# A change to a kernel

A Trainium2 kernel in raw Bass. Each change is traced through the code before it is run; then its result is given, and at the end why.

## The inputs

From the reference program:

~~~python
D_MODEL = 1024
BATCH = 1
SEQ = 512
DEPTH = 2
DEC_BATCH = 8
DEC_SEQ = 8
PAST_LEN = 4096
PAGE_SIZE = 128
N_EVEN = (DEPTH + 1) // 2
N_ODD = DEPTH // 2
HALF = D_MODEL // 2
MLSTM_HEADS = 4
MLSTM_HD = HALF // MLSTM_HEADS
RWKV_HD = 64
RWKV_HEADS = HALF // RWKV_HD
RWKV_W_LORA = 64
RWKV_A_LORA = 64
RWKV_G_LORA = 128
GLA_HEADS = 4
GLA_DK = HALF // 2 // GLA_HEADS
GLA_DV = HALF // GLA_HEADS
GLA_QK = GLA_HEADS * GLA_DK
GLA_GATE_RANK = 16
GLA_TAU = 16.0
S5_CH = HALF
S5_GROUP = 16
S5_GROUPS = S5_CH // S5_GROUP
S5_P = 64
D_FF = ((8 * D_MODEL // 3 + 255) // 256) * 256
CONV_W = 3
CHUNK = 64
EPS = 1e-6
RWKV_LN_EPS = 64e-5
M_INIT = -1e30
MLSTM_COLS = 4 * HALF + 2 * MLSTM_HEADS
RWKV_COLS = 3 * HALF + RWKV_W_LORA + RWKV_A_LORA + RWKV_G_LORA
EVEN_COLS = MLSTM_COLS + RWKV_COLS
GLA_COLS = 2 * GLA_QK + 2 * HALF + GLA_GATE_RANK
ODD_COLS = GLA_COLS + S5_CH
kernel_name = 'hybrid_mlstm_rwkv7_gla_s5_step'
~~~

The reference program's inputs, by name, type and shape:

~~~text
x_prompt: float32 [1, 512, 1024]
x_sample: float32 [8, 8, 1024]
state_mlstm_C: float32 [1, 8, 4, 128, 128]
state_mlstm_n: float32 [1, 8, 4, 128]
state_mlstm_m: float32 [1, 8, 4]
state_rwkv_S: float32 [1, 8, 8, 64, 64]
state_rwkv_shift: float32 [1, 8, 1792]
state_gla_S: float32 [1, 8, 4, 64, 128]
state_s5_re: float32 [1, 8, 32, 64]
state_s5_im: float32 [1, 8, 32, 64]
state_ffn_conv: float32 [2, 8, 2, 5632]
norm_mix: float32 [2, 1024]
norm_ffn: float32 [2, 1024]
norm_final: float32 [1024]
e_w_in: float32 [1, 1024, 3848]
e_b_if: float32 [1, 8]
e_mu: float32 [1, 1792]
e_w0: float32 [1, 512]
e_w_up: float32 [1, 64, 512]
e_a0: float32 [1, 512]
e_a_up: float32 [1, 64, 512]
e_g_up: float32 [1, 128, 512]
e_k_k: float32 [1, 512]
e_k_a: float32 [1, 512]
e_r_k: float32 [1, 512]
e_ln_m_g: float32 [1, 512]
e_ln_r_g: float32 [1, 512]
e_ln_r_b: float32 [1, 512]
e_w_out: float32 [1, 1024, 1024]
o_w_in: float32 [1, 1024, 2064]
o_a_up: float32 [1, 16, 256]
o_a_b: float32 [1, 256]
o_ln_g: float32 [1, 512]
o_lam_re: float32 [1, 32, 64]
o_lam_im: float32 [1, 32, 64]
o_log_step: float32 [1, 32]
o_b_re: float32 [1, 32, 64, 16]
o_b_im: float32 [1, 32, 64, 16]
o_c_re: float32 [1, 32, 16, 64]
o_c_im: float32 [1, 32, 16, 64]
o_d: float32 [1, 512]
o_w_glu: float32 [1, 512, 512]
o_w_out: float32 [1, 1024, 1024]
f_w_up: float32 [2, 1024, 5632]
f_conv_w: float32 [2, 3, 5632]
f_conv_b: float32 [2, 5632]
f_w_down: float32 [2, 2816, 1024]
~~~

## The kernel

This version passes the check below. Parts that the changes do not touch are left out, as marked.

~~~python
from contextlib import ExitStack
import numpy as np
import concourse.bass as bass
from concourse import mybir
from concourse.alu_op_type import AluOpType as ALU
F32 = mybir.dt.float32
ACT = mybir.ActivationFunctionType
AX = mybir.AxisListType
P = 128
D_MODEL, SEQ, DEC_BATCH, DEC_SEQ = 1024, 512, 8, 8
HALF = D_MODEL // 2
NSAMP = DEC_BATCH * DEC_SEQ
T = SEQ + NSAMP
TH = T // 2
KT = D_MODEL // P
D_FF = ((8 * D_MODEL // 3 + 255) // 256) * 256
FT = D_FF // P
# ... lines 18 to 21 left out
L = 128
LR = 64
NCH = SEQ // L
NCR = SEQ // LR
SG, SC, SP = 32, 16, 64
BL = 8
NB = T // BL
NBP = SEQ // BL
GRANK, GLA_TAU = 16, 16.0
# ... lines 31 to 37 left out
E_TILES = 30
O_TILES = 16
ADDS = ("e_out", "down0", "o_out", "down1")
# ... lines 41 to 46 stand in the diff
                  ("o_in", O_TILES), ("o_out", 8), ("ffn1", 2 * FT), ("down1", 8)):
    USE[_name] = _u
# ... lines 49 to 51 left out
for _name, _n in (("norm_mix", 16), ("norm_ffn", 16), ("norm_final", 8), ("mu", 14), ("w0", 4), ("a0", 4),
                  ("k_k", 4), ("k_a", 4), ("r_k", 4), ("ln_m_g", 4), ("ln_r_g", 4), ("ln_r_b", 4),
                  ("a_b", 2), ("o_ln_g", 4), ("o_d", 4), ("sgn", 1), ("b_if", 1)):
# ... lines 55 to 61 left out
for _name, _n in (("ident", 128), ("ones", 128), ("headones", 128), ("scan128", T), ("scan64", T),
                  ("mneg", 128), ("mneg_s", 64), ("gla", GLEV * 128), ("gla_s", 4 * 64),
                  ("rk", 5 * 64), ("rk_s", 5 * 64), ("seq", 8), ("idpair", 64), ("sel", 4 * 128)):
# ... lines 65 to 79 left out
    s, tt = i[:, None], i[None]
# ... lines 81 to 99 left out
class Chain:
    def __init__(self, eng, sem):
        self.eng, self.sem, self.n, self.i, self.per = eng, sem, 0, None, 0
    def __call__(self, ins):
        ins.then_inc(self.sem, 1)
        self.n += 1
        if self.i is None:
# ... lines 107 to 116 stand in the diff
    ctx = ExitStack()
# ... lines 118 to 123 stand in the diff
            def __init__(self):
                self.made = {}
            def __call__(self, name):
                if name not in self.made:
                    self.made[name] = sem(name)
# ... lines 129 to 137 stand in the diff
        ext = sb("ext", P, 2, 2 + SEQ + 10 * DEC_BATCH)
# ... lines 139 to 154 stand in the diff
            return v.rearrange(f"p ({' '.join(names)}) -> p {' '.join(names)}", **dict(zip(names[1:], shape[1:])))
# ... lines 156 to 161 left out
        ident, ones, headones = c_("ident", 128), c_("ones", 128), c_("headones", 128)
        sel = c_("sel", 512, 4).rearrange("p (h n) -> p h n", h=4)
        seqmask = c_("seq", 8)
        def tt(eng, out, a, b, op):
            return eng.tensor_tensor(out, a, b, op)
        def stt(out, a, s, b, op0, op1):
            return nc.vector.scalar_tensor_tensor(out=out, in0=a, scalar=s, in1=b, op0=op0, op1=op1)
        def bc(v, axis, n):
            v = v.unsqueeze(axis)
            shape = list(v.shape)
            shape[axis] = n
# ... lines 173 to 178 stand in the diff
        lora = at(W0, 2, 512)
        wif = at(W0 + 1024, KT, 36)
# ... lines 181 to 185 left out
        W2 = W1 + 8 * T
# ... lines 187 to 201 left out
        wlm = at(W4 + 128, 4, 8)
# ... lines 203 to 209 stand in the diff
        rkp = at(W1, 4, T)
# ... lines 211 to 214 left out
        PF = at(X0 + 1536, 2, 4, 64)
# ... lines 216 to 222 left out
        UVm = dring[:, 0:4096].rearrange("p (a q j n) -> p a q j n", a=2, q=4, j=8)
        actv = at(0, FT, T)
# ... lines 225 to 234 stand in the diff
        def all_free(eng, name, n):
            for s in range(2):
                eng.wait_ge(FREE[s], (USE[name] + n) // 2 + 1)
# ... lines 238 to 240 left out
        wad = at(10048, KT, GRANK)
# ... lines 242 to 263 left out
        ZZ = at(21504, 2, SG, NB)
# ... lines 265 to 268 left out
        gt = at(24064, SG, SC)
# ... lines 270 to 276 stand in the diff
        x0st = dring[:, 0:256].rearrange("p (g j) -> p g j", g=SG)
        x0sw = dring[:, 4352:4608].rearrange("p (g j) -> p g j", g=SG)
        SO = dring[:, 4608:4896].rearrange("p (g j) -> p g j", g=SG)
        st1 = dring[:, 4896:5152].rearrange("p (g j) -> p g j", g=SG)
        st2 = dring[:, 5152:5408].rearrange("p (g j) -> p g j", g=SG)
        tab = sqf[:, 0:768].rearrange("p (k g) -> p k g", g=SG)
        cur = sqf[:, 768:960].rearrange("p (a k g) -> p a k g", a=2, k=3)
# ... lines 284 to 292 left out
        def odd_sp(sp, stream, out):
# ... lines 294 to 297 left out
            sp.wait_ge(S("proj_done"), USE["o_in"] + O_TILES)
# ... lines 299 to 302 left out
            sp.dma_start(o["sG"], SSg).then_inc(S("sG_written"), 16)
            sp.wait_ge(S("ycat"), 12)
# ... lines 305 to 311 stand in the diff
                         up.rearrange("p a s b -> p a (s b)")).then_inc(S("u_scratched"), 16)
# ... lines 313 to 318 left out
            sp.wait_ge(S("s5_kc"), 8)
# ... lines 320 to 325 stand in the diff
            yv = y_scr.rearrange("(g c) t b -> t c g b", c=SC)
            for t in range(BL):
                sp.dma_start(yv[t], Yb[SC * t:SC * t + SC]).then_inc(S("y_scratched"), 16)
# ... lines 329 to 345 stand in the diff
            pool.wait_ge(S("s5_lam"), 1)
            neg = v_("sgn")
            chain(G.tensor_scalar(Gy[:, :, 0, :], BC4[:, 2], neg, -1.0, ALU.mult, ALU.mult))
            chain(G.tensor_scalar(gsw[:, 0], BC4[:, 3], neg, None, ALU.mult))
            for k in range(BL):
                g, sw, nsw = Gy[:, :, k, :], gsw[:, k % 2], gsw[:, (k + 1) % 2]
                r, i = bc(lr, 2, SC), bc(lis, 2, SC)
                chain(tt(G, Gy[:, :, k + 1, :], g, r, ALU.mult))
                chain(tt(G, gt, sw, i, ALU.mult))
                chain(tt(G, Gy[:, :, k + 1, :], Gy[:, :, k + 1, :], gt, ALU.subtract))
                chain(tt(G, nsw, sw, r, ALU.mult))
                chain(tt(G, gt, g, i, ALU.mult))
                tt(G, nsw, nsw, gt, ALU.add).then_inc(S("s5_g"), 1)
# ... lines 359 to 372 stand in the diff
                    last = mm(PP[2 + t][:, a, 0:TH], aup[:, t * P:(t + 1) * P], adown[:, a * TH:(a + 1) * TH])
# ... lines 374 to 377 left out
            for c in range(NCH + 1):
                n, c0 = (L, L * c) if c < NCH else (NSAMP, SEQ)
# ... lines 380 to 453 left out
            for b in range(8):
                if b >= 2:
                    pe.wait_ge(S("s5_zc"), b - 1)
                for e in range(4):
# ... lines 458 to 464 stand in the diff
                for e in range(4):
# ... lines 466 to 471 left out
            pe.wait_ge(S("glu_in"), 16)
            for m in range(4):
                for a in range(2):
                    for k in range(4):
# ... lines 476 to 485 stand in the diff
            evac("o_in", 2, 6, ACT.Copy, zo[:, 2:8, :])
            evac("o_in", 8, 4, ACT.Silu, zo[:, 8:12, :])
# ... lines 488 to 504 left out
            for c in range(NCH + 1):
                n, c0 = (L, L * c) if c < NCH else (NSAMP, SEQ)
# ... lines 507 to 516 left out
                act.sem_inc(S("hn_src"), 1)
# ... lines 518 to 524 stand in the diff
            A(t_c, t_c, ACT.Sin).then_inc(S("s5_trig"), 1)
            for b in range(8):
                act.wait_ge(S("s5_ft"), b + 1)
                A(FZT[:, 4 * b:4 * b + 4, :].rearrange("p a b -> p (a b)"), bank(b % 2), ACT.Copy).then_inc(
# ... lines 529 to 534 left out
            for b in range(8):
                act.wait_ge(S("s5_z"), b + 1)
                A(ZZ[:, 0, 4 * b:4 * b + 4, :].rearrange("p a b -> p (a b)"), bank(4 + b % 2)[:, 0:4 * NB],
                  ACT.Copy).then_inc(S("s5_zc"), 1)
            for b in range(8):
                act.wait_ge(S("s5_y"), b + 1)
                A(Yb[:, 4 * b:4 * b + 4, :].rearrange("p a b -> p (a b)"), bank(6 + b % 2)[:, 0:4 * NB],
                  ACT.Copy).then_inc(S("s5_yc"), 1)
# ... lines 543 to 545 left out
# ... lines 546 to 553 stand in the diff
                la, b_ = LA[:, t, :], BC[:, t, :]
                chain(stt(la, la, 0.0, b_, ALU.min, ALU.subtract))
# ... lines 556 to 626 left out
            for t in range(2):
# ... lines 628 to 630 left out
                tt(V, s4, s4, PP[t][:, :, :], ALU.add).then_inc(S("gs_st"), 1)
            head_norm("gn", zo[:, 0:4, :], LAX, GDV, mean=False)
            dve.wait_ge(S("sG_written"), 16)
            for h in range(4):
                stt(hT[:, h, :], zo[:, h, :], v_("o_ln_g", h), zo[:, 8 + h, :], ALU.mult,
                    ALU.mult).then_inc(S("ycat"), 1)
            dve.wait_ge(S("ycat"), 12)
# ... lines 638 to 644 stand in the diff
# ... lines 645 to 651 left out
                if shift:
# ... lines 653 to 659 stand in the diff
# ... lines 660 to 710 left out
            with dve.Fori(0, NBP // 2) as i:
                chain.loop(i, 8)
                for e in range(2):
                    z = ZZ[:, :, :, bass.ds(2 * i + e, 1)].rearrange("p k g a -> p k (g a)")
# ... lines 715 to 727 stand in the diff
# ... lines 728 to 731 left out
# ... lines 732 to 750 stand in the diff
                sp.dma_start(o[name], src).then_inc(S("out_written"), 16)
            sp.dma_start(cst[:], d["consts"]).then_inc(S("consts_in"), 16)
# ... lines 753 to 755 left out
            sp.dma_start(wif, d["w_if"]).then_inc(S("e_small_in"), 16)
# ... lines 757 to 773 left out
            sp.dma_start(o["sC"], Csf).then_inc(S("sC_written"), 16)
# ... lines 775 to 778 left out
            sp.wait_ge(S("rs_st"), 1)
# ... lines 780 to 786 stand in the diff
            if do_odd:
                odd_sp(sp, stream, out)
# ... lines 789 to 814 stand in the diff
                for k in range(KT):
                    pe.wait_ge(S("sq_ready"), 8 * n + k + 1)
# ... lines 817 to 844 stand in the diff
# ... lines 845 to 853 left out
            def mlstm():
# ... lines 855 to 870 left out
                for c in range(NCH + 1):
                    n, c0 = (L, L * c) if c < NCH else (NSAMP, SEQ)
# ... lines 873 to 928 left out
            def rwkv():
# ... lines 930 to 1088 left out
                for p in range(RP):
                    pe.wait_ge(S("rw_bonusc"), p + 1)
                    for a in range(2):
                        last = mm(PP[p][:, a, 0:TH], lora[:, 1, p * P:(p + 1) * P], zr[:, 13, a * TH:(a + 1) * TH])
# ... lines 1093 to 1118 stand in the diff
        def _(act):
            A = nc.scalar.activation
            chain = Chain(act, S("act_chain"))
            def norm(n):
                for k in range(KT):
                    if n == 0:
                        act.wait_ge(S("x_in"), 16 * KT)
                    else:
                        act.wait_ge(FREE[k % 2], USE[ADDS[n - 1]] // 2 + k // 2 + 2)
                    if 8 * n + k >= 2:
                        act.wait_ge(S("sq_used"), 8 * n + k - 1)
# ... lines 1130 to 1135 stand in the diff
                        act.wait_ge(S("proj_done"), 2 * i + (USE[name] + j0 + s + 1))
                        out = dst[:, bass.ds(2 * i + s, 1), :].rearrange("p a n -> p (a n)")
                        A(halves(out), pair(s), func, scale=scale).then_inc(FREE[s], 1)
            def to_ext(s, lead):
                e = ext[:, s, :]
                A(e[:, lead:lead + TH], PP[s][:, 0, 0:TH], ACT.Copy)
                A(e[:, lead + TH:lead + SEQ], PP[s][:, 1, 0:SEQ - TH], ACT.Copy)
                samp = e[:, lead + SEQ:lead + SEQ + (8 + lead) * 8].rearrange("p (j n) -> p j n", j=8)
                return A(samp[:, :, lead:lead + 8],
                         PP[s][:, 1, SEQ - TH:TH].rearrange("p (j n) -> p j n", j=8), ACT.Copy)
            def head_norm(nm, src, sqs, n, eps, mean=True):
                for h in range(4):
                    act.wait_ge(S("hn_xc" if mean else "hn_src"), HN[nm] + h + 1)
                    A(sqs[:, h, :], src[:, h, :], ACT.Square).then_inc(S("hn_sq"), 1)
                for h in range(4):
                    act.wait_ge(S("hn_var"), HN[nm] + h + 1)
# ... lines 1152 to 1165 stand in the diff
            chain(A(halves(r_f), PP[2][32:36, :, 0:TH], ACT.Identity, bias=v_("b_if", rows=4, r0=32)))
# ... lines 1167 to 1182 left out
            for c in range(NCH + 1):
                n, c0 = (L, L * c) if c < NCH else (NSAMP, SEQ)
# ... lines 1185 to 1231 left out
            for c in range(NCR + 1):
                if c >= 2:
                    act.wait_ge(S("rk_s"), c - 1)
                for q in range(2):
                    act.wait_ge(S("rk_tok"), 2 * c + q + 1)
                    A(tok[:, c % 2, 2 * q:2 * q + 2, :, :].rearrange("p a b c -> p (a b c)"), bank(4)[:, 0:384],
                      ACT.Copy).then_inc(S("rk_tokc"), 1)
# ... lines 1239 to 1242 left out
            r1_copy(NCR)
# ... lines 1244 to 1254 stand in the diff
        def _(dve):
            V = nc.vector
            chain = Chain(dve, S("dve_chain"))
            def norm(n, vname, k0, out=None):
                dve.wait_ge(S("rms_sqrt"), n + 1)
                chain(V.reciprocal(rstd[:, :], rstd[:, :]))
# ... lines 1261 to 1266 stand in the diff
                        dve.wait_ge(S("proj_done"), 2 * i + (USE[name] + s + 1))
                        x = xT[:, bass.ds(2 * i + s, 1), :].rearrange("p a n -> p (a n)")
                        tt(V, halves(x), pair(s), halves(x), ALU.add).then_inc(FREE[s], 1)
            def head_norm(nm, src, sqs, n, mean=True):
# ... lines 1271 to 1275 left out
                for h in range(4):
# ... lines 1277 to 1288 stand in the diff
                        samp = e[:, 2 + SEQ:2 + SEQ + 80].rearrange("p (j n) -> p j n", j=8)
                        par = convp[:, l, :].rearrange("p (t s k) -> p t s k", s=2, k=4)[
                            :, bass.ds(i, 1), s, :].rearrange("p a k -> p (a k)")
                        cin = convin.rearrange("p (t s) k -> p t s k", s=2)[:, bass.ds(i, 1), s, :].rearrange(
                            "p a k -> p (a k)").rearrange("p (j n) -> p j n", j=8)
                        cout = convout.rearrange("p (t s) k -> p t s k", s=2)[:, bass.ds(i, 1), s, :].rearrange(
                            "p a k -> p (a k)")
                        chain(V.tensor_copy(samp[:, :, 0:2], cin))
                        c = cv[:, s, :]
                        cs = c[:, SEQ:T].rearrange("p (j n) -> p j n", j=8)
                        V.tensor_scalar(c[:, 0:SEQ], e[:, 0:SEQ], par[:, 0:1], par[:, 3:4], ALU.mult, ALU.add)
                        chain(V.tensor_scalar(cs, samp[:, :, 0:8], par[:, 0:1], par[:, 3:4], ALU.mult, ALU.add))
                        for k in (1, 2):
                            stt(c[:, 0:SEQ], e[:, k:k + SEQ], par[:, k:k + 1], c[:, 0:SEQ], ALU.mult, ALU.add)
                            ins = stt(cs, samp[:, :, k:k + 8], par[:, k:k + 1], cs, ALU.mult, ALU.add)
                            if k == 1 or s == 0:
                                chain(ins)
                            else:
                                ins.then_inc(S("gate_conv"), 1)
                        V.tensor_copy(cout[:, 0:2], e[:, SEQ:SEQ + 2])
                        V.tensor_copy(cout[:, 2:18].rearrange("p (j n) -> p j n", j=8),
                                      samp[:, :, 8:10]).then_inc(S(f"ext_free{s}"), 1)
# ... lines 1311 to 1317 stand in the diff
                chain(V.tensor_tensor_scan(r_B, c_("scan128", T, 4), r_f, 0.0, ALU.mult, ALU.add))
                dve.wait_ge(S("e_small_in"), 80)
# ... lines 1320 to 1375 left out
            def mlstm():
# ... lines 1377 to 1386 left out
                for c in range(NCH + 1):
                    n, c0 = (L, L * c) if c < NCH else (NSAMP, SEQ)
# ... lines 1389 to 1475 left out
            def rwkv():
# ... lines 1477 to 1485 left out
                def level(c, k):
                    top = 5 if c < NCR else 2
                    for q in range(2):
# ... lines 1489 to 1494 left out
                        else:
                            dst = new[:, :, 1, :] if k < top else PF[:, c % 2, 2 * q:2 * q + 2, :]
# ... lines 1497 to 1537 left out
                for p in range(RP):
                    dve.wait_ge(S("rw_gate"), p + 1)
                    tt(V, halves(hT[:, 4 + p, :]), halves(yr[:, p, :]), pair(p), ALU.mult).then_inc(S("ycat"), 1)
            sq_tmp = sq
            for s in range(2):
                dve.sem_inc(FREE[s], 1)
            dve.wait_ge(S("vec_in"), 16)
# ... lines 1545 to 1562 stand in the diff
def _tiles(w):
# ... lines 1564 to 1569 left out
def host_arrays(x_prompt, x_sample, state_mlstm_C, state_mlstm_n, state_mlstm_m, state_rwkv_S, state_rwkv_shift,
# ... lines 1571 to 1585 left out
    wif = np.zeros((D_MODEL, 36), np.float32)
    wif[:, 0:4], wif[:, 32:36] = w[:, m4:m4 + 4], w[:, m4 + 4:m4 + 8]
    d["w_if"] = wif.reshape(KT, P, 36).transpose(1, 0, 2)
    d["w_down"] = np.concatenate([_tiles(a) for a in f_w_down])
# ... lines 1590 to 1661 left out
    return tuple(np.ascontiguousarray(a) for a in out)
~~~

## The check

Each version is built for the chip and then run in the instruction-level simulator with its race detector on. The run must end, and the outputs must be finite and agree with the reference within bounds. A version can fail by a data race, a semaphore race, a deadlock, NaN or inf, wrong values, a read of memory that it has not written, or a refusal by the build. The simulator fills memory that was never written with NaN and refuses most reads of bytes that still belong to an earlier tile. The race detector takes semaphore waits and drains, with what follows from them, as order. Queue order serves between TensorE's matmuls and transposes, except in the row-tile case below; on another engine it does not order a compute instruction's write after an earlier compute instruction's read, whatever the distance. It also counts as data races, when nothing orders them, two engines on one PSUM bank and 32-partition quadrant, reads included; two matmuls from different row tiles of one tiling mode into one bank and quadrant; and two Pool instructions in which different Q7 cores both read or both write the same 16 partitions, the cores being counted from each operand's start partition. A wait on an engine's compute instruction covers its earlier compute instructions. Most reads of SBUF or PSUM bytes last written under another tensor's name are refused, padding included.

## Change 1, to the kernel above

~~~diff
--- before.py
+++ after.py
@@ -41,6 +41,17 @@
 RUNS = {"e_in": (0, E_TILES), "e_out": (30, 8), "ffn0": (38, 2 * FT),
         "o_in": (38 + 2 * FT, O_TILES), "o_out": (54 + 2 * FT, 8), "ffn1": (62 + 2 * FT, 2 * FT)}
 W_TILES = 62 + 4 * FT
+DCH = ((0, 8), (8, 7), (15, 7))
+CHUNK0 = {}
+_u = 0
+for _name, _n in (("e_in", E_TILES), ("e_out", 8), ("ffn0", 2 * FT), ("down0", 24),
+                  ("o_in", O_TILES), ("o_out", 8), ("ffn1", 2 * FT), ("down1", 24)):
+    CHUNK0[_name] = _u
+    _u += _n
+SPLIT = {"e_in": 0, "e_out": 1, "ffn0": 2, "o_in": 3, "o_out": 4, "ffn1": 5}
+NEXT = {"e_in": "e_out", "e_out": "ffn0", "ffn0": "down0", "down0": "o_in", "o_in": "o_out", "o_out": "ffn1",
+        "ffn1": "down1", "down1": None}
+AHEAD = FT - KT
 USE = {}
 _u = 0
 for _name, _n in (("e_in", E_TILES), ("e_out", 8), ("ffn0", 2 * FT), ("down0", 8),
@@ -107,10 +118,12 @@
             self.eng.wait_ge(self.sem, self.n)
         else:
             self.eng.wait_ge(self.sem, self.i * self.per + self.n)
-    def loop(self, i, per):
+    def loop(self, i, per, first=0):
         self.i, self.per, self.start = i, per, self.n
+        self.n -= per * first
+        self.first = first
     def end_loop(self, times):
-        assert self.n - self.start == self.per, (self.n - self.start, self.per)
+        assert self.n + self.per * self.first - self.start == self.per, (self.n - self.start, self.per)
         self.n = self.start + self.per * times
         self.i = None
 def program(nc, d, o, stages):
@@ -118,6 +131,10 @@
     with ctx:
         def sb(name, *shape):
             return ctx.enter_context(nc.sbuf_tensor(name, list(shape), F32))
+        def both(name, *shape):
+            with nc.sbuf_tensor(name + "_r", list(shape), mybir.dt.float32r) as rounded:
+                pass
+            return sb(name, *shape), rounded
         def sem(name):
             return ctx.enter_context(nc.semaphore(name))
         class Sems:
@@ -129,9 +146,9 @@
                 return self.made[name]
         S = Sems()
         xT = sb("xT", P, KT, T)
-        hT = sb("hT", P, KT, T)
+        hT, hT_r = both("hT", P, KT, T)
         w_ring = sb("w_ring", P, 2, KT * P)
-        down_ring = sb("down_ring", P, 2, FT * P)
+        dual, dual_r = both("dual", P, 5632)
         cst = sb("cst", P, NCONST)
         vec = sb("vec", P, NVEC)
         convp = sb("convp", P, 2, CONVC)
@@ -139,16 +156,21 @@
         rstd = sb("rstd", P, T)
         sq = sb("sq", P, 2, T)
         NA = 28600
+        R0, R1_ = (0, 12672), (15896, 12672)
+        with nc.sbuf_tensor("arena_r0", [P, R0[1]], mybir.dt.float32r) as arena_r0:
+            with nc.sbuf_tensor("gap", [P, R1_[0] - R0[1]], F32):
+                with nc.sbuf_tensor("arena_r1", [P, R1_[1]], mybir.dt.float32r) as arena_r1:
+                    pass
         arena = sb("arena", P, NA)
         PP = [ctx.enter_context(nc.psum_tensor(f"PP{i}", [P, 2, 512], F32)) for i in range(4)]
         def bank(b, n=512):
             return PP[b // 2][:, b % 2, 0:n]
         def pair(i):
             return PP[i][:, :, 0:TH]
-        def at(off, *shape):
+        def at(off, *shape, mem=None):
             n = int(np.prod(shape))
             assert off + n <= NA, (off, n)
-            v = arena[:, off:off + n]
+            v = (arena if mem is None else mem)[:, off:off + n]
             if len(shape) == 1:
                 return v
             names = [f"a{i}" for i in range(len(shape))]
@@ -173,6 +195,10 @@
             return v.to_broadcast(shape)
         def mm(out, lhsT, rhs, start=True, stop=True):
             return nc.tensor.matmul(out, lhsT, rhs, start=start, stop=stop)
+        def mm3(out, w, w_low, x, x_low, start, stop):
+            mm(out, w, x, start, False)
+            mm(out, w, x_low, False, False)
+            return mm(out, w_low, x, False, stop)
         zm = at(0, 16, T)
         zr = at(9216, 14, T)
         W0 = 9216 + 14 * T
@@ -203,7 +229,26 @@
         r_mp, r_rl, r_dec, r_m0, r_mo = (rsm[0:4, k, :] for k in range(5))
         Cs = hT[:, :, :].rearrange("p a b -> p (a b)")[:, 0:4128].rearrange("p (h j n) -> p h j n", h=4, j=8)
         Csf = hT[:, :, :].rearrange("p a b -> p (a b)")[:, 0:4128].rearrange("p (g n) -> p g n", n=129)
-        dring = down_ring[:, :, :].rearrange("p a b -> p (a b)")
+        dring = dual[:, :]
+        class Rounded:
+            def __init__(self, f, r):
+                self.f, self.r = f, r
+        def on(where, off, *shape):
+            n = int(np.prod(shape))
+            if where == DUAL:
+                return Rounded(at(off, *shape, mem=dual), at(off, *shape, mem=dual_r))
+            r, base = (arena_r0, 0) if off < R1_[0] else (arena_r1, R1_[0])
+            assert off - base + n <= R1_[1]
+            return Rounded(at(off, *shape), at(off - base, *shape, mem=r))
+        DUAL, ARENA = 0, 1
+        w_hi, w_lo = (on(DUAL, o, 2, KT * P) for o in (0, 2 * KT * P))
+        wif_hi = on(DUAL, 5248, KT, 36)
+        wif_lo = on(ARENA, W2 + 6 * T, KT, 36)
+        wad_hi, wad_lo = (on(DUAL, 5248 + KT * GRANK * k, KT, GRANK) for k in range(2))
+        H_HI = {"e_in": [on(ARENA, W2 + T * k, T) for k in range(6)] + [on(DUAL, 4096 + T * k, T)
+                                                                      for k in range(2)]}
+        for name_, off in (("e_out", 4608), ("ffn0", 15896), ("o_in", 22848), ("o_out", 4608), ("ffn1", 15896)):
+            H_HI[name_] = [on(ARENA, off + T * k, T) for k in range(KT)]
         Km = dring[0:64, 0:4096].rearrange("p (h j n) -> p h j n", h=4, j=8)
         AR = at(0, 4, 2, T)
         BK = at(4608, 4, 2, T)
@@ -225,10 +270,11 @@
         cv = at(12672, 3, T)
         convin = at(14400, 2 * FT, 16)
         convout = at(15104, 2 * FT, 18)
+        act_lo = on(ARENA, 0, FT, T)
+        act_hi = on(ARENA, 15896, FT, T)
         block = ctx.enter_context(nc.Block())
         do_odd = stages > 1
         WL = [S("w_landed0"), S("w_landed1")]
-        DL = [S("down_landed0"), S("down_landed1")]
         FREE = [S("psum_free0"), S("psum_free1")]
         runs = ["e_in", "e_out", "ffn0"] + (["o_in", "o_out", "ffn1"] if do_odd else [])
         last_tile = RUNS[runs[-1]][0] + RUNS[runs[-1]][1]
@@ -270,7 +316,7 @@
         XX = at(26112, SG, NB + 1)
         BC4 = at(26112, 4, SG, SC)
         up = dring[:, 0:4 * T].rearrange("p (a s b) -> p a s b", a=4, s=BL)
-        wglu = dring[:, 2304:4352].rearrange("p (k n) -> p k n", k=4)
+        wglu = at(9216, 4, HALF)
         LAX = at(14784, 4, T)
         Yf_tok = at(0, 4, T)
         sgl = at(2304, 4, T)
@@ -305,7 +351,6 @@
             sp.wait_ge(S("out_written"), 16 * 6)
             sp.dma_start(tab[:, 0:3, :], d["s5_lam"]).then_inc(S("s5_in"), 16)
             sp.dma_start(BC4, d["s5_bc"]).then_inc(S("s5_in"), 16)
-            sp.dma_start(wglu, d["w_glu"]).then_inc(S("glu_in"), 16)
             sp.dma_start(x0sw, d["s5_x0"][:, 1]).then_inc(S("x0_in"), 16)
             sp.wait_ge(S("s5_up"), 1)
             sp.dma_start(u_scr.rearrange("(a p) s b -> p a (s b)", p=P),
@@ -320,6 +365,7 @@
             for s in range(BL):
                 sp.dma_start(Mt[SC * s:SC * s + SC, :, SC * s:P], Kb[:, :, 0:P - SC * s]).then_inc(S("M_in"), 16)
             sp.wait_ge(S("s5_zc"), 8)
+            sp.dma_start(wglu, d["w_glu"]).then_inc(S("glu_in"), 16)
             for r in range(2):
                 sp.dma_start(ZZ[64 * r:64 * r + 64, 1], ZZ[64 - 64 * r:128 - 64 * r, 0]).then_inc(S("zsw_in"), 16)
             sp.wait_ge(S("s5_yc"), 8)
@@ -329,17 +375,20 @@
             sp.wait_ge(S("y_scratched"), 16 * BL)
             sp.dma_start(Yf.rearrange("p a s b -> p a (s b)"),
                          y_scr.rearrange("(a p) s b -> p a (s b)", p=P)).then_inc(S("Y_in"), 16)
-            sp.wait_ge(S("s5_so"), 1)
+            sp.wait_ge(S("s5_scan"), 1)
             out("s5", SO)
             stream("o_out")
+            sp.wait_ge(S("proj_done"), USE["ffn1"])
+            sp.wait_ge(S("out_written"), 16 * 7)
+            sp.dma_start(convin, d["conv_state"][1]).then_inc(S("convin_in"), 16)
             stream("ffn1")
+            stream("down1")
             for s in range(2):
                 sp.wait_ge(S(f"ext_free{s}"), 1 + 7 + 2 * FT)
             out("conv1", convout)
             sp.wait_ge(S("h_ready"), 40)
             out("y", hT[:])
-        def odd_pool(pool):
-            chain = Chain(pool, S("pool_chain"))
+        def odd_pool(pool, chain):
             G = nc.gpsimd
             pool.wait_ge(S("ycat"), 12)
             G.memset(Mt.rearrange("p a b -> p (a b)"), 0.0).then_inc(S("s5_mzero"), 1)
@@ -359,14 +408,15 @@
                 pool.wait_ge(S("s5_g"), k + 1)
         def odd_pe(pe, norm, project, head_norm):
             norm(2)
-            pe.wait_ge(S("h_ready"), 24)
-            pe.wait_ge(S("o_small_in"), 32)
+            pe.wait_ge(S("h_lo"), 32)
+            pe.wait_ge(S("small_split"), 2)
             for a in range(2):
+                h = slice(a * TH, (a + 1) * TH)
                 for k in range(KT):
-                    last = mm(PP[2][0:GRANK, a, 0:TH], wad[:, k, :], hT[:, k, a * TH:(a + 1) * TH], k == 0,
-                              k == KT - 1)
+                    last = mm3(PP[2][0:GRANK, a, 0:TH], wad_hi.r[:, k, :], wad_lo.r[:, k, :],
+                               H_HI["o_in"][k].r[:, h], hT_r[:, k, h], k == 0, k == KT - 1)
             last.then_inc(S("ad_done"), 1)
-            project("o_in", hT)
+            project("o_in")
             pe.wait_ge(S("ad_copied"), 1)
             for t in range(2):
                 for a in range(2):
@@ -458,7 +508,7 @@
                     last = mm(bank(4 + b % 2)[:, e * NB:(e + 1) * NB], FZT[:, 4 * b + e, :], Ub[:, 4 * b + e, :])
                 last.then_inc(S("s5_z"), 1)
             pe.wait_ge(S("M_in"), 16 * BL)
-            pe.wait_ge(S("s5_scan"), 1)
+            pe.wait_ge(S("s5_scan"), 2)
             for b in range(8):
                 if b >= 2:
                     pe.wait_ge(S("s5_yc"), b - 1)
@@ -476,10 +526,10 @@
                         last = mm(PP[m][:, a, 0:TH], wglu[:, k, m * P:(m + 1) * P], Yf_tok[:, k, a * TH:(a + 1) * TH],
                                   k == 0, k == 3)
                 last.then_inc(S("s5_glu"), 1)
-            pe.wait_ge(S("ycat"), 16)
-            project("o_out", hT)
-        def odd_act(act, A, chain, norm, evac, head_norm):
+            project("o_out")
+        def odd_act(act, A, chain, norm, evac, head_norm, split_h):
             norm(2)
+            split_h("o_in")
             act.wait_ge(S("ad_done"), 1)
             A(halves(adown), PP[2][0:GRANK, :, 0:TH], ACT.Copy).then_inc(S("ad_copied"), 1)
             evac("o_in", 0, 2, ACT.Copy, zo[:, 0:2, :], GDK ** -0.5)
@@ -518,7 +568,7 @@
             head_norm("gn", zo[:, 0:4, :], LAX, GDV, EPS, mean=False)
             act.wait_ge(S("ycat"), 12)
             act.wait_ge(S("s5_in"), 32)
-            A(t_s, l_st, ACT.Exp).then_inc(S("s5_step"), 1)
+            A(t_s, l_st, ACT.Exp).then_inc(S("s5_trig"), 1)
             act.wait_ge(S("s5_ab"), 1)
             A(t_er, t_a, ACT.Exp)
             A(t_s, t_s, ACT.Sin)
@@ -546,8 +596,10 @@
             for m in range(4):
                 act.wait_ge(S("s5_glu"), m + 1)
                 A(halves(sgl[:, m, :]), pair(m), ACT.Sigmoid).then_inc(S("s5_sig"), 1)
-        def odd_dve(dve, V, chain, norm, residual, head_norm):
+            split_h("o_out")
+        def odd_dve(dve, V, chain, norm, residual, head_norm, split_h):
             norm(2, "norm_mix", 8)
+            split_h("o_in")
             dve.wait_ge(S("out_written"), 16 * 5)
             for t in range(2):
                 dve.wait_ge(S("gl_sp"), t + 1)
@@ -638,7 +690,7 @@
             for k in range(4):
                 last = V.tensor_copy(up[:, k], zo[:, 12 + k, :].rearrange("p (b s) -> p s b", s=BL))
             last.then_inc(S("s5_up"), 1)
-            dve.wait_ge(S("s5_step"), 1)
+            dve.wait_ge(S("s5_trig"), 1)
             chain(tt(V, t_a, l_re, t_s, ALU.mult))
             chain(tt(V, t_b, l_im, t_s, ALU.mult))
             for out, shift in ((t_s, 0.0), (t_c, np.pi / 2)):
@@ -653,7 +705,7 @@
                     ins.then_inc(S("s5_ab"), 1)
                 else:
                     chain(ins)
-            dve.wait_ge(S("s5_trig"), 1)
+            dve.wait_ge(S("s5_trig"), 2)
             chain(tt(V, lr, t_er, t_c, ALU.mult))
             chain(tt(V, li, t_er, t_s, ALU.mult))
             V.tensor_scalar(lis, li, v_("sgn"), None, ALU.mult).then_inc(S("s5_lam"), 1)
@@ -715,13 +767,13 @@
                     dst = XX[:, :, bass.ds(2 * i + e + 1, 1)].rearrange("p g a -> p (g a)")
                     step(cur[:, e], cur[:, 1 - e], z, dst)
                 chain.end_loop(NBP // 2)
-            V.tensor_copy(SO[:, :, 0], cur[:, 0, 0, :]).then_inc(S("s5_end"), 1)
+            V.tensor_copy(SO[:, :, 0], cur[:, 0, 0, :])
             dve.wait_ge(S("x0_in"), 32)
             x0 = x0st
             tt(V, st1, x0, bc(lr8, 2, 8), ALU.mult)
             chain(tt(V, st2, x0sw, bc(lis8, 2, 8), ALU.mult))
             chain(tt(V, st1, st1, st2, ALU.add))
-            tt(V, SO[:, :, 1:9], st1, ZZ[:, 0, :, NBP:NB], ALU.add).then_inc(S("s5_so"), 1)
+            tt(V, SO[:, :, 1:9], st1, ZZ[:, 0, :, NBP:NB], ALU.add).then_inc(S("s5_scan"), 1)
             V.tensor_copy(XX[:, :, NBP:NB], x0).then_inc(S("s5_scan"), 1)
             dve.wait_ge(S("Y_in"), 16)
             dve.wait_ge(S("s5_y"), 8)
@@ -732,19 +784,50 @@
             for m in range(4):
                 dve.wait_ge(S("s5_sig"), m + 1)
                 tt(V, hT[:, 4 + m, :], Yf_tok[:, m, :], sgl[:, m, :], ALU.mult).then_inc(S("ycat"), 1)
+            split_h("o_out")
             residual("o_out")
         @block.sync
         def _(sp):
             def stream(name):
-                t0, n = RUNS[name]
-                n = min(n, last_tile - t0 - 2)
-                if n <= 0:
+                c0 = CHUNK0[name]
+                if name in RUNS:
+                    t0, n = RUNS[name]
+                    with sp.Fori(0, (n - 2) // 2) as i:
+                        for s in range(2):
+                            sp.wait_ge(S("w_split"), 2 * i + (c0 + s + 1))
+                            sp.dma_start(w_ring[:, s, :], d["w"][bass.ds(2 * i + (t0 + 2 + s), 1)].rearrange(
+                                "a p n -> p (a n)")).then_inc(WL[s], 16)
+                    done = c0 + n
+                else:
+                    l = int(name[4:])
+                    def load(e, i):
+                        tile, j = e // 3, e % 3
+                        k0, nk = DCH[j]
+                        if i is None:
+                            sp.wait_ge(S("w_split"), c0 + e - 1)
+                            src = d["w_down"][8 * l + tile, :, k0 * P:(k0 + nk) * P]
+                        else:
+                            sp.wait_ge(S("w_split"), 6 * i + (c0 + e - 1))
+                            src = d["w_down"][bass.ds(2 * i + (8 * l + tile), 1), :, k0 * P:(k0 + nk) * P].rearrange(
+                                "a p n -> p (a n)")
+                        sp.dma_start(w_ring[:, e % 2, 0:nk * P], src).then_inc(WL[e % 2], 16)
+                    with sp.Fori(0, 3) as i:
+                        for e in range(2, 8):
+                            load(e, i)
+                    for e in range(20, 24):
+                        load(e, None)
+                    done = c0 + 24
+                nxt = NEXT[name]
+                if nxt is None:
                     return
-                with sp.Fori(0, n // 2) as i:
-                    for s in range(2):
-                        sp.wait_ge(S("proj_done"), 2 * i + (USE[name] + s + 1))
-                        sp.dma_start(w_ring[:, s, :], d["w"][bass.ds(2 * i + (t0 + 2 + s), 1)].rearrange(
-                            "a p n -> p (a n)")).then_inc(WL[s], 16)
+                for s in range(2):
+                    sp.wait_ge(S("w_split"), done + s - 1)
+                    if nxt in RUNS:
+                        sp.dma_start(w_ring[:, s, :], d["w"][RUNS[nxt][0] + s]).then_inc(WL[s], 16)
+                    else:
+                        k0, nk = DCH[s]
+                        sp.dma_start(w_ring[:, s, 0:nk * P], d["w_down"][8 * int(nxt[4:]), :, k0 * P:(k0 + nk) * P]
+                                     ).then_inc(WL[s], 16)
             nout = [0]
             def out(name, src):
                 nout[0] += 16
@@ -780,7 +863,10 @@
             sp.dma_start(o["sS"], SS).then_inc(S("sS_written"), 16)
             stream("e_out")
             sp.wait_ge(S("sS_written"), 16)
+            sp.wait_ge(S("proj_done"), USE["ffn0"])
+            sp.dma_start(convin, d["conv_state"][0]).then_inc(S("convin_in"), 16)
             stream("ffn0")
+            stream("down0")
             for s in range(2):
                 sp.wait_ge(S(f"ext_free{s}"), 1 + 7 + FT)
             out("conv0", convout)
@@ -789,26 +875,62 @@
             if not do_odd:
                 all_free(sp, "down0", 8)
                 out("y", xT[:])
-            sp.wait_ge(S("sC_written"), 16)
+            for n in ("sC_written", "sS_written", "sG_written"):
+                sp.wait_ge(S(n), 16)
             sp.wait_ge(S("out_written"), nout[0])
         @block.gpsimd
         def _(pool):
+            G = nc.gpsimd
+            chain = Chain(pool, S("pool_chain"))
+            def split(w, hi, lo, sem):
+                one = ones[:, 0:w.shape[1]] if len(w.shape) == 3 else ones[:, 0:1]
+                one = bc(ones[:, 0:1], 1, w.shape[1]) if len(w.shape) == 3 else one
+                chain(tt(G, hi.r, w, one.to_broadcast(list(w.shape)), ALU.mult))
+                tt(G, lo.r, w, hi.f, ALU.subtract).then_inc(sem, 1)
+            def chunk(s, n=KT * P):
+                hi, lo = (Rounded(v.f[:, s, 0:n], v.r[:, s, 0:n]) for v in (w_hi, w_lo))
+                split(w_ring[:, s, 0:n], hi, lo, S("w_split"))
+            def project(name, first=0):
+                with pool.Fori(first, RUNS[name][1] // 2) as i:
+                    chain.loop(i, 2, first)
+                    for s in range(2):
+                        pool.wait_ge(WL[s], 16 * i + 16 * (CHUNK0[name] // 2 + 1))
+                        pool.wait_ge(S("proj_done"), 2 * i + (USE[name] + s - 1))
+                        chunk(s)
+                    chain.end_loop(RUNS[name][1] // 2 - first)
             def down(l):
-                pool.wait_ge(S("proj_done"), USE["e_out" if l == 0 else "o_out"] + 8)
-                if l == 1:
-                    pool.wait_ge(S("out_written"), 16 * 7)
-                pool.dma_start(convin, d["conv_state"][l]).then_inc(S("convin_in"), 16)
-                for s in range(2):
-                    pool.dma_start(down_ring[:, s, :], d["w_down"][8 * l + s]).then_inc(DL[s], 16)
-                with pool.Fori(0, 3) as i:
-                    for s in range(2):
-                        pool.wait_ge(S("proj_done"), 2 * i + (USE[f"down{l}"] + s + 1))
-                        pool.dma_start(down_ring[:, s, :], d["w_down"][bass.ds(2 * i + (8 * l + 2 + s), 1)].rearrange(
-                            "a p n -> p (a n)")).then_inc(DL[s], 16)
+                pool.wait_ge(S("proj_done"), USE[f"down{l}"] - 1)
+                with pool.Fori(0, 4) as i:
+                    chain.loop(i, 6)
+                    for e in range(6):
+                        tile, j = e // 3, e % 3
+                        pool.wait_ge(WL[e % 2], 48 * i + 16 * (CHUNK0[f"down{l}"] // 2 + e // 2 + 1))
+                        if j == 1:
+                            pool.wait_ge(S("proj_done"), 2 * i + (USE[f"down{l}"] + tile))
+                        else:
+                            pool.wait_ge(S("chunk_used"), 4 * i + (16 * l + 2 * tile + (j == 2)))
+                        chunk(e % 2, DCH[j][1] * P)
+                    chain.end_loop(4)
+            pool.wait_ge(S("consts_in"), 16)
+            pool.wait_ge(S("e_small_in"), 16 * 5)
+            split(wif, wif_hi, wif_lo, S("small_split"))
+            for s in range(2):
+                pool.wait_ge(WL[s], 16)
+                chunk(s)
+            project("e_in", 1)
+            pool.wait_ge(S("rs_st"), 1)
+            project("e_out")
+            project("ffn0")
             down(0)
-            if do_odd:
-                odd_pool(pool)
-                down(1)
+            pool.wait_ge(S("chunk_used"), 16)
+            pool.wait_ge(S("o_small_in"), 32)
+            split(wad, wad_hi, wad_lo, S("small_split"))
+            project("o_in")
+            odd_pool(pool, chain)
+            pool.wait_ge(S("s5_scan"), 2)
+            project("o_out")
+            project("ffn1")
+            down(1)
         @block.tensor
         def _(pe):
             def norm(n):
@@ -817,28 +939,38 @@
                     for a in range(2):
                         last = mm(PP[3][:, a, 0:TH], ones, sq[:, k % 2, a * TH:(a + 1) * TH], k == 0, k == KT - 1)
                     last.then_inc(S("sq_used"), 1)
-            def project(name, rhs):
+            def project(name):
                 t0, n = RUNS[name]
+                pe.wait_ge(S("h_lo"), 8 * (SPLIT[name] + 1))
                 with pe.Fori(0, n // 2) as i:
                     for s in range(2):
-                        pe.wait_ge(WL[s], 16 * i + 16 * (t0 // 2 + 1))
+                        pe.wait_ge(S("w_split"), 2 * i + (CHUNK0[name] + s + 1))
                         pe.wait_ge(FREE[s], i + (USE[name] // 2 + 1))
                         for a in range(2):
+                            h = slice(a * TH, (a + 1) * TH)
                             for k in range(KT):
-                                last = mm(PP[s][:, a, 0:TH], w_ring[:, s, k * P:(k + 1) * P],
-                                          rhs[:, k, a * TH:(a + 1) * TH], k == 0, k == KT - 1)
+                                c = slice(k * P, (k + 1) * P)
+                                last = mm3(PP[s][:, a, 0:TH], w_hi.r[:, s, c], w_lo.r[:, s, c],
+                                           H_HI[name][k].r[:, h], hT_r[:, k, h], k == 0, k == KT - 1)
                         last.then_inc(S("proj_done"), 1)
             def down(l):
-                pe.wait_ge(S("act_ready"), FT * (l + 1))
+                c0 = CHUNK0[f"down{l}"]
                 with pe.Fori(0, 4) as i:
                     for s in range(2):
-                        pe.wait_ge(DL[s], 16 * i + 16 * (4 * l + 1))
                         pe.wait_ge(FREE[s], i + (USE[f"down{l}"] // 2 + 1))
-                        for a in range(2):
-                            for k in range(FT):
-                                last = mm(PP[s][:, a, 0:TH], down_ring[:, s, k * P:(k + 1) * P],
-                                          actv[:, k, a * TH:(a + 1) * TH], k == 0, k == FT - 1)
-                        last.then_inc(S("proj_done"), 1)
+                        for j, (k0, nk) in enumerate(DCH):
+                            c = (3 * s + j) % 2
+                            pe.wait_ge(S("w_split"), 6 * i + (c0 + 3 * s + j + 1))
+                            pe.wait_ge(S("act_lo"), FT * l + (AHEAD if k0 + nk <= AHEAD else FT if k0 + nk == FT
+                                                              else k0 + nk))
+                            for a in range(2):
+                                h = slice(a * TH, (a + 1) * TH)
+                                for k in range(k0, k0 + nk):
+                                    b = slice((k - k0) * P, (k - k0 + 1) * P)
+                                    last = mm3(PP[s][:, a, 0:TH], w_hi.r[:, c, b], w_lo.r[:, c, b],
+                                               act_hi.r[:, (k + KT) % FT, h], act_lo.r[:, k, h], k == 0,
+                                               k == FT - 1)
+                            last.then_inc(S("proj_done" if j == 2 else "chunk_used"), 1)
             def head_norm(nm, src, sqs, avg, mean=True):
                 if mean:
                     for h in range(4):
@@ -1093,26 +1225,25 @@
                     last.then_inc(S("rw_gate"), 1)
             pe.wait_ge(S("consts_in"), 16)
             norm(0)
-            pe.wait_ge(S("h_ready"), 8)
-            pe.wait_ge(S("e_small_in"), 16 * 5)
+            pe.wait_ge(S("h_lo"), 8)
+            pe.wait_ge(S("small_split"), 1)
             for a in range(2):
+                h = slice(a * TH, (a + 1) * TH)
                 for k in range(KT):
-                    last = mm(PP[2][0:36, a, 0:TH], wif[:, k, :], hT[:, k, a * TH:(a + 1) * TH], k == 0, k == KT - 1)
+                    last = mm3(PP[2][0:36, a, 0:TH], wif_hi.r[:, k, :], wif_lo.r[:, k, :],
+                               H_HI["e_in"][k].r[:, h], hT_r[:, k, h], k == 0, k == KT - 1)
             last.then_inc(S("gates_done"), 1)
-            project("e_in", hT)
+            project("e_in")
             mlstm()
             rwkv()
-            pe.wait_ge(S("ycat"), 8)
-            project("e_out", hT)
+            project("e_out")
             norm(1)
-            pe.wait_ge(S("h_ready"), 16)
-            project("ffn0", hT)
+            project("ffn0")
             down(0)
             if do_odd:
                 odd_pe(pe, norm, project, head_norm)
                 norm(3)
-                pe.wait_ge(S("h_ready"), 32)
-                project("ffn1", hT)
+                project("ffn1")
                 down(1)
                 norm(4)
         @block.scalar
@@ -1130,6 +1261,14 @@
                     A(sq[:, k % 2, :], xT[:, k, :], ACT.Square).then_inc(S("sq_ready"), 1)
                 act.wait_ge(S("sq_used"), 8 * n + 8)
                 A(halves(rstd[:, :]), pair(3), ACT.Sqrt, scale=1.0 / D_MODEL, bias=EPS).then_inc(S("rms_sqrt"), 1)
+            def split_h(name):
+                q = SPLIT[name]
+                for k in range(KT):
+                    if name[1:] == "_out":
+                        act.wait_ge(S("ycat"), (0 if name == "e_out" else 8) + k + 1)
+                    else:
+                        act.wait_ge(S("h_ready"), 8 * {"e_in": 0, "ffn0": 1, "o_in": 2, "ffn1": 3}[name] + k + 1)
+                    A(H_HI[name][k].r, hT[:, k, :], ACT.Copy).then_inc(S("h_hi"), 1)
             def evac(name, j0, n, func, dst, scale=1.0):
                 with act.Fori(0, n // 2) as i:
                     for s in range(2):
@@ -1152,14 +1291,25 @@
                     A(halves(sqs[:, h, :]), pair(h), ACT.Sqrt, scale=1.0 / n, bias=eps).then_inc(S("hn_std"), 1)
             def ffn(l):
                 base = USE[f"ffn{l}"]
-                with act.Fori(0, FT) as i:
-                    for s in range(2):
-                        act.wait_ge(S("proj_done"), 2 * i + (base + s + 1))
-                        act.wait_ge(S(f"ext_free{s}"), i + (1 + 7 + FT * l))
-                        to_ext(s, 2).then_inc(FREE[s], 1)
-                    act.wait_ge(S("gate_conv"), i + (1 + FT * l))
-                    A(cv[:, 2, :], cv[:, 1, :], ACT.Silu).then_inc(S("silu_done"), 1)
+                for first, end in ((0, AHEAD), (AHEAD, FT)):
+                    with act.Fori(first, end) as i:
+                        for s in range(2):
+                            act.wait_ge(S("proj_done"), 2 * i + (base + s + 1))
+                            act.wait_ge(S(f"ext_free{s}"), i + (1 + 7 + FT * l))
+                            to_ext(s, 2).then_inc(FREE[s], 1)
+                        act.wait_ge(S("gate_conv"), i + (1 + FT * l))
+                        A(cv[:, 2, :], cv[:, 1, :], ACT.Silu).then_inc(S("silu_done"), 1)
+                        if end == AHEAD:
+                            act.wait_ge(S("act_ready"), i + (1 + FT * l))
+                            src, dst = (v[:, bass.ds(i + o, 1), :].rearrange("p a n -> p (a n)")
+                                        for v, o in ((actv, 0), (act_hi.r, KT)))
+                            A(dst, src, ACT.Copy).then_inc(S("act_hi"), 1)
+                act.wait_ge(S("proj_done"), base + 2 * FT)
+                for k in range(AHEAD, FT):
+                    act.wait_ge(S("act_ready"), k + 1 + FT * l)
+                    A(act_hi.r[:, k - AHEAD, :], actv[:, k, :], ACT.Copy).then_inc(S("act_hi"), 1)
             norm(0)
+            split_h("e_in")
             act.wait_ge(S("vec_in"), 16)
             act.wait_ge(S("gates_done"), 1)
             A(halves(r_i), PP[2][0:4, :, 0:TH], ACT.Identity, bias=v_("b_if", rows=4))
@@ -1244,11 +1394,15 @@
             u_copy(NCR)
             y_copy(NCR)
             head_norm("rn", yr, AR[:, :, 0, :], RHD, RWKV_EPS)
+            split_h("e_out")
             norm(1)
+            act.wait_ge(S("out_written"), 16 * 4)
+            split_h("ffn0")
             ffn(0)
             if do_odd:
-                odd_act(act, A, chain, norm, evac, head_norm)
+                odd_act(act, A, chain, norm, evac, head_norm, split_h)
                 norm(3)
+                split_h("ffn1")
                 ffn(1)
                 norm(4)
         @block.vector
@@ -1261,6 +1415,10 @@
                 for k in range(KT):
                     stt(hT[:, k, :], xT[:, k, :], v_(vname, k0 + k), rstd[:, :], ALU.mult,
                         ALU.mult).then_inc(S("h_ready"), 1)
+            def split_h(name):
+                for k in range(KT):
+                    dve.wait_ge(S("h_hi"), 8 * SPLIT[name] + k + 1)
+                    tt(V, hT_r[:, k, :], hT[:, k, :], H_HI[name][k].f, ALU.subtract).then_inc(S("h_lo"), 1)
             def residual(name):
                 with dve.Fori(0, 4) as i:
                     for s in range(2):
@@ -1277,12 +1435,9 @@
                     dve.wait_ge(S("hn_std"), HN[nm] + h + 1)
                     chain(V.reciprocal(sqs[:, h, :], sqs[:, h, :]))
                     chain(tt(V, src[:, h, :], src[:, h, :], sqs[:, h, :], ALU.mult))
-            def ffn(l):
+            def conv_pair(l, i):
                 base = USE[f"ffn{l}"] // 2
-                dve.wait_ge(S("convin_in"), 16 * (l + 1))
-                chain(V.memset(ext[:, :, 0:2], 0.0))
-                with dve.Fori(0, FT) as i:
-                    chain.loop(i, 7)
+                if True:
                     for s in range(2):
                         dve.wait_ge(FREE[s], i + (base + 2))
                         e = ext[:, s, :]
@@ -1311,7 +1466,23 @@
                     dve.wait_ge(S("silu_done"), i + (1 + FT * l))
                     out = actv[:, bass.ds(i, 1), :].rearrange("p a n -> p (a n)")
                     tt(V, out, cv[:, 0, :], cv[:, 2, :], ALU.mult).then_inc(S("act_ready"), 1)
-                    chain.end_loop(FT)
+            def ffn(l):
+                chain(V.memset(ext[:, :, 0:2], 0.0))
+                dve.wait_ge(S("convin_in"), 16 * (l + 1))
+                for first, end in ((0, AHEAD), (AHEAD, FT)):
+                    with dve.Fori(first, end) as i:
+                        chain.loop(i, 7, first)
+                        conv_pair(l, i)
+                        if end == AHEAD:
+                            dve.wait_ge(S("act_hi"), i + (1 + FT * l))
+                            lo, x, hi = (v[:, bass.ds(i + o, 1), :].rearrange("p a n -> p (a n)")
+                                         for v, o in ((act_lo.r, 0), (actv, 0), (act_hi.f, KT)))
+                            tt(V, lo, x, hi, ALU.subtract).then_inc(S("act_lo"), 1)
+                        chain.end_loop(end - first)
+                for k in range(AHEAD, FT):
+                    dve.wait_ge(S("act_hi"), k + 1 + FT * l)
+                    tt(V, act_lo.r[:, k, :], actv[:, k, :], act_hi.f[:, k - AHEAD, :],
+                       ALU.subtract).then_inc(S("act_lo"), 1)
             def mlstm_rows():
                 dve.wait_ge(S("ml_softplus"), 1)
                 chain(stt(r_f, r_f, 0.0, r_B, ALU.min, ALU.subtract))
@@ -1545,18 +1716,22 @@
             dve.wait_ge(S("consts_in"), 16)
             dve.wait_ge(S("x_in"), 16 * KT)
             norm(0, "norm_mix", 0)
+            split_h("e_in")
             mlstm_rows()
             token_shift()
             mlstm()
             rwkv_prep()
             rwkv()
+            split_h("e_out")
             residual("e_out")
             norm(1, "norm_ffn", 0)
+            split_h("ffn0")
             ffn(0)
             residual("down0")
             if do_odd:
-                odd_dve(dve, V, chain, norm, residual, head_norm)
+                odd_dve(dve, V, chain, norm, residual, head_norm, split_h)
                 norm(3, "norm_ffn", 8)
+                split_h("ffn1")
                 ffn(1)
                 residual("down1")
                 norm(4, "norm_final", 0)
~~~

### Trace

1. Hunks in order.
- Constants: `DCH`, `CHUNK0`, `SPLIT`, `NEXT`, `AHEAD` (FT is 22, so 14).
- `Chain.loop` gains `first`; `end_loop` adjusts its assertion.
- `both` makes a float32r tensor, closes it, and then makes the float32 tensor. `hT_r` and `dual_r` come from it; `arena_r0` and `arena_r1` are made and closed before `arena`.
- `at` gains `mem`; `mm3` issues three matmuls per product.
- `Rounded`, `on`, `w_hi`, `w_lo`, `wif_*`, `wad_*`, `H_HI`, `act_lo` and `act_hi` are views over dual, arena and their float32r twins.
- `wglu` moves to arena 9216 and its load moves after `s5_zc`; `s5_step`, `s5_end` and `s5_so` fold into other semaphores.
- Sync streams weight tiles and down chunks, paced by `w_split`.
- Pool splits weights, including `wif` and `wad`.
- PE uses `mm3` everywhere in projections and waits on `h_lo`, `act_lo` and `w_split`.
- Scalar and vector get `split_h`; `ffn` is cut at 14.

2. Space. The old down ring held 2 * 22 * 128 = 5632 words and `dual` holds 5632. The closed twins add nothing if the same space is handed out again. `wif_hi` ends at 5248 + 288 = 5536. `wad_lo` ends at 5248 + 256 = 5504. `act_hi` ends at 15896 + 12672 = 28568, under 28600. Space closes.

3. Does `Chain.loop(i, 2, 1)` count correctly in Pool's e_in? Before it, `wif` and two chunks give n = 3. The loop sets n to 1; the first chained instruction gives n = 2, and at i = 1 the wait is 1 * 2 + 2 = 4, which is the true fourth increment. At the end n = 3, and 3 + 2 - 3 = 2 = per. Afterwards n = 3 + 2 * 14 = 31. This holds.

4. Can weight slots be overwritten early in e_in? At i = 1, s = 0 Pool waits `proj_done` >= 1, so tile 0 is done with `w_hi` slot 0. At s = 1 it waits 2. The last trip, i = 14, waits 28 and 29. Sync reloads `w_ring` slot s on `w_split` >= 2i + s + 1, after Pool's `lo` instruction, which follows the waited `hi` instruction. No overwrite is found.

5. Do the down chunks deadlock? Chunk e = 0 waits `chunk_used` 0; e = 1 waits `proj_done` at USE; e = 2 waits `chunk_used` 1, the use of chunk 0; e = 3 waits 2, the use of chunk 1; e = 4 waits USE + 1, the use of chunk 2. At i = 3, e = 5 waits 12 + 2 + 1 = 15, which is the first chunk of tile 7. Sync loads e = 2 to 19 in the loop and 20 to 23 after it, 24 in all with the two preloaded. The WL wait at i = 3, e = 5 adds 144 + 48 to the base, matching the twelfth load of that parity. This closes.

6. Do activation slots collide? `act_hi` slot i + 8 is filled for i = 0..13, slots 8 to 21, while `H_HI["ffn0"]` lies in slots 0 to 7. Slots 0 to 7 are filled only after `proj_done` reaches base + 44. PE reads slot (k + 8) % 22, so k = 14 gives slot 0, which matches k - AHEAD. For k = 8..14 PE waits `act_lo` 15. This closes.

7. In-place split: scalar reads `hT[:, k, :]` and increments `h_hi`; vector waits 8 * SPLIT + k + 1 before writing `hT_r`. PE waits `h_lo` at 8 * (SPLIT + 1). For e_in that is 8. Order is present.

8. Merged semaphores. `s5_trig` 1 comes from the exponent and 2 from the last Sin, both on scalar, with `s5_ab` between them. `s5_scan` is raised twice by vector in order; Sync takes 1 for SO, while Pool and PE take 2. The counts have a single producer each.

9. Operand names. Who wrote each read byte, and under which name? Pool's first work is `split(wif, wif_hi, wif_lo, ...)`. It issues `chain(tt(G, hi.r, w, ..., ALU.mult))`, where `hi.r` is `dual_r`, words 5248 to 5535. It then issues `tt(G, lo.r, w, hi.f, ALU.subtract)`, where `hi.f` is `at(off, *shape, mem=dual)`, the tensor named `dual`. Both sit on the same bytes if the closed twin's space is reused, which the scheme needs. The bytes were last written as `dual_r` and are read as `dual`.

10. Does anything rename them between? The chain wait orders the two instructions and writes nothing. No write through `dual` to those words stands between. The check refuses most reads of bytes last written under another tensor's name. The pair therefore meets that refusal on every schedule. If the space were not reused, `hi.f` would read bytes never written, which falls under the same heading.

11. The pattern repeats. `A(H_HI[name][k].r, hT[...])` writes `arena_r1` or `dual_r`, and vector reads `H_HI[name][k].f`, under `arena` or `dual`. `chunk` does it for `w_hi`, and the ffn does it with `act_hi.r` and `act_hi.f`. By contrast the PE operands (`w_hi.r`, `hT_r`, `act_lo.r`) are read under the names that wrote them.

12. Would the build stop it sooner? The writes round into float32r tensors, and the matmul operands all carry that type, so a check on rounded producers has what it needs. The Trainium skill's PSUM page gives one bank as 512 fp32 columns; 288 columns fit. Whether a closed tensor's handle is rejected at build is not shown. Some aliasing regions (`W1`, `odd_sp` buffers) stand in left-out lines and are not guessed at.

13. Weighing. Loop counts, slots and semaphore values close. The one certain item is the cross-name read in `split`, reached as soon as constants and small weights have landed, before any projection. A refused memory read is forecast as the first failure; a build refusal over types or handles is the smaller alternative, and a simulator that tolerates the twin names is the route to a pass.

Verdict before the run: it reads memory that it has not written, or goes out of bounds (chance of passing: 30 in 100).

### Result

The version read memory that it had not written, or went out of bounds.

~~~text
RuntimeError: Attempt to read data for sbuf tensor dual (id: 11) accessed memory that's potentially conflicting with
  - dual_r (line 135, 
~~~

## Trying a fix

Steps 9 to 11 found this fault. `dual`, id 11, is the name read through `hi.f`; `dual_r`, whose entry cites line 135 before the message is cut, is the writer through `hi.r`. Each subtraction must read the high part through its writer's name, in `split`, `split_h` and `ffn` alike.

~~~diff
--- before.py
+++ after.py
@@ -887,5 +887,5 @@
                 one = bc(ones[:, 0:1], 1, w.shape[1]) if len(w.shape) == 3 else one
                 chain(tt(G, hi.r, w, one.to_broadcast(list(w.shape)), ALU.mult))
-                tt(G, lo.r, w, hi.f, ALU.subtract).then_inc(sem, 1)
+                tt(G, lo.r, w, hi.r, ALU.subtract).then_inc(sem, 1)
             def chunk(s, n=KT * P):
                 hi, lo = (Rounded(v.f[:, s, 0:n], v.r[:, s, 0:n]) for v in (w_hi, w_lo))
@@ -1419,5 +1419,5 @@
                 for k in range(KT):
                     dve.wait_ge(S("h_hi"), 8 * SPLIT[name] + k + 1)
-                    tt(V, hT_r[:, k, :], hT[:, k, :], H_HI[name][k].f, ALU.subtract).then_inc(S("h_lo"), 1)
+                    tt(V, hT_r[:, k, :], hT[:, k, :], H_HI[name][k].r, ALU.subtract).then_inc(S("h_lo"), 1)
             def residual(name):
                 with dve.Fori(0, 4) as i:
@@ -1477,10 +1477,10 @@
                             dve.wait_ge(S("act_hi"), i + (1 + FT * l))
                             lo, x, hi = (v[:, bass.ds(i + o, 1), :].rearrange("p a n -> p (a n)")
-                                         for v, o in ((act_lo.r, 0), (actv, 0), (act_hi.f, KT)))
+                                         for v, o in ((act_lo.r, 0), (actv, 0), (act_hi.r, KT)))
                             tt(V, lo, x, hi, ALU.subtract).then_inc(S("act_lo"), 1)
                         chain.end_loop(end - first)
                 for k in range(AHEAD, FT):
                     dve.wait_ge(S("act_hi"), k + 1 + FT * l)
-                    tt(V, act_lo.r[:, k, :], actv[:, k, :], act_hi.f[:, k - AHEAD, :],
+                    tt(V, act_lo.r[:, k, :], actv[:, k, :], act_hi.r[:, k - AHEAD, :],
                        ALU.subtract).then_inc(S("act_lo"), 1)
             def mlstm_rows():
~~~

All four subtractions now read the high part under the name that wrote it, with the same bytes, counts and waits, and no space is added. The new risk is a float32 operand beside a float32r operand in one `tensor_tensor`, which the build might refuse or the simulator treat differently. A second risk is a race or another cross-name read in left-out regions that share the arena, hidden until now because the first failure came before any projection. Chance of passing: 57 in 100.

The patched version passed the check.

The pass confirms that the renamed reads answer the refusal and that the build accepts float32 beside float32r inputs, a risk the forecast named. The patch changes no address, count or wait, so the program does the same work and only the check falls quiet. It gives up no overlap. No run tested the patch's three hunks separately, and the patched version was not run on a chip. The forecast's worry over left-out regions was a guess.

## Why change 1 failed

The rule that decides the case comes from the check: most reads of bytes last written under another tensor's name are refused. Before the change, `hT`, `down_ring` and `arena` had only their float32 names, and neither the twins nor the subtractions existed.

From the code, only the checker objects: writer and reader use the same four-byte words, with the chain wait on Pool and the `h_hi` and `act_hi` waits on vector already ordering them.

The trace in hindsight. The forecast was right. Steps 9 and 10 decided it, by asking under which name `hi.f` reads what `hi.r` wrote.

Step 1 is false in saying that `s5_end` folds into another semaphore: the diff drops its increment from the copy into `SO[:, :, 0]` and puts none in its place.

Step 4 is false: "The last trip, i = 14, waits 28 and 29". The wait is `2 * i + (USE[name] + s - 1)` with USE 0, which gives 27 and 28.

Step 11 is false in saying scalar "writes `arena_r1` or `dual_r`": `e_out` and `o_out` start at 4608, below 15896, so those go to `arena_r0`.

Step 10's branch about unreused space was a guess; the message's conflict shows that the overlay is real. Step 12 left the builder open, and the patched version settles that the build accepts its operands. The further cross-name reads of step 11 are absent from the patched version.

To carry over. Where a change gives the same bytes two tensor names, check for every read that its name is the one that last wrote those bytes, even when the waits already order the pair.
